# A change to a kernel

A Trainium2 kernel in raw Bass. Each change is traced through the code before it is run; then its result is given, and at the end why.

## The inputs

From the reference program:

~~~python
D_MODEL = 2048
BATCH = 1
SEQ = 256
DEPTH = 1
GLA_HEADS = 4
GLA_DK = D_MODEL // 16
GLA_DV = D_MODEL // 8
GLA_GATE_RANK = 16
GLA_GATE_TAU = 16.0
GLA_CHUNK = 64
CONV_WIDTH = 4
NSA_HEADS = 8
NSA_KV_HEADS = 2
NSA_GROUP = NSA_HEADS // NSA_KV_HEADS
NSA_HEAD_DIM = 128
CMP_BLOCK = 32
CMP_STRIDE = 16
CMP_HIDDEN = 128
SEL_BLOCK = 64
SEL_TOPK = 16
WINDOW = 512
Q_BLOCK = 128
D_FF = -(-8 * D_MODEL // (3 * 256)) * 256
EPS = 1e-6
NEG = -1e30
GLA_QK = GLA_HEADS * GLA_DK
GLA_VW = GLA_HEADS * GLA_DV
GLA_QKV = 2 * GLA_QK + GLA_VW
NSA_QW = NSA_HEADS * NSA_HEAD_DIM
NSA_KVW = NSA_KV_HEADS * NSA_HEAD_DIM
MIX_WIDTH = GLA_VW + NSA_QW
PROJ_SIZES = (GLA_QKV, GLA_GATE_RANK, GLA_VW, NSA_QW, NSA_KVW, NSA_KVW, NSA_KVW, NSA_KVW, NSA_KVW, NSA_KVW, 3 * NSA_HEADS)
PROJ_WIDTH = sum(PROJ_SIZES)
DEPTH_2 = 2
GRID_W = 64
CTX_LEN = 256
HEAD_DIM = 128
HALF_DIM = HEAD_DIM // 2
AXIS_FREQS = HEAD_DIM // 4
ROPE_THETA = 10000.0
N_HEADS_A = 8
N_KV_A = 2
N_HEADS_B = 8
N_KV_B = 2
def setup_inputs(seed=0):
    out = dict(first_inputs(seed))
    for name, value in second_inputs(seed + 1).items():
        if name != "x":
            out[name + "_2"] = value
    return out
def setup_inputs(seed=0):
    import zlib
    import numpy as np
    out = dict(_drawn_inputs(seed))
    spreads = {}
    factors = {'attn_norm_g': 4.352,
     'gla_gate_w2': 3.897,
     'gla_gate_b': 64.0,
     'gla_norm_g': 6.178,
     'nsa_q_norm_g': 8.0,
     'nsa_kc_norm_g': 46.251,
     'nsa_ks_norm_g': 8.0,
     'nsa_kw_norm_g': 8.0,
     'cmp_k_pos': 8.0,
     'ffn_norm_g': 10.877,
     'ev_pre_g_2': 3.793,
     'ev_post_g_2': 200.0,
     'ev_q_norm_2': 28.233,
     'ev_k_norm_2': 25.368,
     'ev_sink_2': 8.0,
     'od_mod_b_2': 9.674,
     'od_pre_g_2': 142.291,
     'od_post_g_2': 200.0,
     'cmp_v_pos': 8.0,
     'ev_mod_b_2': 4.012,
     'od_pool_scale_2': 22.47}
    for name, (base, spread) in spreads.items():
        noise = np.random.default_rng([zlib.crc32(name.encode()), seed]).standard_normal(out[name].shape)
        drawn = base * np.exp(spread * noise) if base else spread * noise
        out[name] = __import__('jax').numpy.asarray(drawn.astype(out[name].dtype))
    for name, factor in factors.items():
        out[name] = (out[name] * factor).astype(out[name].dtype)
    return out
~~~

## The kernel

This version passes the check below. Parts that the changes do not touch are left out, as marked.

~~~python
from contextlib import ExitStack
import numpy as np
import concourse.bass as bass
from concourse import mybir
F32 = mybir.dt.float32
F32R = mybir.dt.float32r
ACT = mybir.ActivationFunctionType
ALU = mybir.AluOpType
AX = mybir.AxisListType
P = 128
T = 256
TT = T // P
# ... lines 13 to 22 left out
FFN_TILES = 5632 // P
CHUNKS = (16, 16, 12)
assert sum(CHUNKS) == FFN_TILES
# ... lines 26 to 29 left out
STAGES = [("last", 1), ("conv", 16), ("gout", 8), ("nkv", 12), ("nq", 8), ("outg", 8), ("outn", 8),
          ("up0", 32), ("down0", 16), ("up1", 32), ("down1", 16), ("up2", 12), ("up2b", 12), ("down2", 16),
          ("ev_kv", 8), ("ev_q", 8), ("ev_q2", 8), ("ev_z", 16), ("ev_out", 16),
          ("od_u", 16), ("od_z", 16), ("pool", 4), ("od_out", 16)]
FIRST, COUNT = {}, {}
_s = 0
for _n, _c in STAGES:
    FIRST[_n], COUNT[_n] = _s, _c
# ... lines 38 to 47 left out
STORED = {n: FIRST[n] for n in FIRST}
STORED["pool"], STORED["od_z"] = FIRST["od_z"], FIRST["od_z"] + COUNT["pool"]
CMP_HALVES = 4
MOD_TILES = 96
MOD_GROUPS = {"up0": 0, "down0": 1, "up1": 2, "down1": 3, "up2": 4, "up2b": 5,
              "ev_kv": 6, "ev_q": 7, "ev_q2": 8, "ev_z": 9, "ev_out": 10, "od_z": 11}
SECOND = ("up0", "up1")
MOD_STAGES = list(MOD_GROUPS)
assert len(MOD_STAGES) == MOD_TILES // 8
def products(stage, k):
    if stage not in MOD_GROUPS:
        return ()
    n = COUNT[stage]
# ... lines 61 to 67 stand in the diff
    return sum(COUNT[n] for n in JOINT[:JOINT.index(stage)]) + k + 1
BOTH = (0, 1, 2, 3)
MOD_BANK = {"ev_kv": 4, "ev_q": 6, "ev_q2": 6, "ev_out": 7}
def mod_vecs(stage):
    return 2 if MOD_GROUPS[stage] in BOTH else 1
def mod_sums(stage, c):
    return sum(mod_vecs(n) for n in MOD_STAGES[:MOD_STAGES.index(stage)]) + c + 1
SUMS_OF = {"down0": "up0", "up1": "down0", "down1": "up1", "up2": "down1", "up2b": "up2", "down2": "up2b",
           "ev_q": "ev_kv", "ev_q2": "ev_q", "ev_z": "ev_q2", "ev_out": "ev_z"}
SUMS_STEP = {"ev_q2": 1, "ev_z": 1}
# ... lines 78 to 111 left out
def steps(eng, stage, body, first=0, last=0, splits=(), between=None):
    n = COUNT[stage]
# ... lines 114 to 163 left out
def half_width(i, s, c):
    short = c == 1 and FIRST["down2"] <= s < FIRST["down2"] + COUNT["down2"]
    return (CHUNKS[2] - 8) * P if short and isinstance(i, int) else HALF
def build(nc, x, ctx_in, w_main, w_side, cols_in, cons_in, gla_masks_in, counts_in, gate_w2_in, cmp_w2_in, out):
    stack = ExitStack()
    with stack:
        K = 1024
        sems = {}
        def S(name):
            if name not in sems:
                sems[name] = stack.enter_context(nc.semaphore(name))
            return sems[name]
# ... lines 176 to 178 left out
        RAW, HI, LO, SIDE, RES, B, A, PR, CO = (0, 16 * K, 32 * K, 48 * K, 64 * K, 80 * K, 112 * K, 144 * K, 189 * K)
# ... lines 180 to 187 left out
        b_act, a_act = ba_act[:, 0, :, :, :], ba_act[:, 1, :, :, :]
        a_hi, a_lo = a_act[:, :, 0, :], a_act[:, :, 1, :]
        b_hi, b_lo = b_act[:, :, 0, :], b_act[:, :, 1, :]
# ... lines 191 to 201 left out
        gate_w2 = small("gate_w2", [P, 512])
        cmp_w2 = small("cmp_w2", [P, 2, P])
# ... lines 204 to 226 left out
        od_rs = small("od_rs", [P, T])
# ... lines 228 to 273 left out
        c_den = at("c_den", n_small + 2208, [P, TT, 2])
        c_p = at("c_p", n_small + 2240, [P, 2, TT, 2, N_CMP])
        f_sum = at("f_sum", PR + 38 * K, [P, 2, T])
        f_sq = at("f_sq", PR + 41 * K, [P, 2, 2, T])
        up_x = at("up_x", PR + 36 * K, [P, 2, T])
        sg = at("sg", PR + 40 * K, [P, 1, T])
        gated = at("gated", PR + 41 * K, [P, 2, T])
        sq_tile = at("sq_tile", PR + 43 * K, [P, 2, T])
# ... lines 282 to 287 stand in the diff
        e_qsq = at("e_qsq", A + 24 * K, [P, 2, 2, T])
        e_rot = at("e_rot", A + 28 * K, [P, 2, 2, T])
        e_prob = at("e_prob", PR + 32 * K, [P, 2, TT, 2, T])
        e_prob_t = at("e_prob_t", A + 16 * K, [P, 2, 4, TT, P])
        od_act = at("od_act", A, [P, 16, 2, T + 2], F32R)
        u_t = at("u_t", PR + K // 2, [P, 16, T])
        f_a = at("f_a", PR + 16 * K + K // 2, [P, 4, T + 8])
        f_b = at("f_b", PR + 21 * K, [P, 4, T + 8])
        pooled = at("pooled", PR + 26 * K, [P, 16, T])
        z_act = at("z_act", PR + 26 * K, [P, 16, T])
        ps = stack.enter_context(nc.psum_tensor("ps", [P, 8, 512], F32))
# ... lines 299 to 315 left out
        halves_used = S("halves_used")
# ... lines 317 to 320 left out
        silu_ready = S("silu_ready")
# ... lines 322 to 330 left out
        def _(sp):
# ... lines 332 to 342 left out
            sp.dma_start(gate_w2[0:16, :], gate_w2_in).then_inc(S("small_in"), 16)
            sp.dma_start(cmp_w2[:, :, :], cmp_w2_in).then_inc(S("small_in"), 16)
# ... lines 345 to 348 left out
            def loads(stage):
                s0, s1 = max(FIRST[stage], 2), FIRST[stage] + COUNT[stage]
                stored = 2 * (STORED[stage] - FIRST[stage])
# ... lines 352 to 360 left out
            for stage, count in STAGES:
                if FIRST[stage] < FIRST_LAYER:
                    continue
                loads(stage)
                if stage == "down0":
                    sp.wait_ge(dve_read, dve_reads("down0"))
# ... lines 367 to 375 left out
        def _(pool):
            def side_load(i, n, free):
                if free is not None:
                    pool.wait_ge(*free)
# ... lines 380 to 426 left out
            def loads_and_low(stage):
                m0 = group_start(stage) + 2
                for k in range(16):
                    side_load(0, m0 + k + 2 * CMP_HALVES, (mods_added, m0 + k - 1))
                    pool.wait_ge(S("low_out"), low_outs(stage, k))
# ... lines 432 to 435 left out
            mod_loads(2, group_start("down0") + 2)
            loads_and_low("down0")
            mod_loads(group_start("up1") + 2, group_start("down1") + 2)
            loads_and_low("down1")
            mod_loads(group_start("up2") + 2, group_start("ev_kv") + 2)
            for k in range(16):
                add_square(1, k)
            mod_loads(group_start("ev_kv") + 2, group_start("ev_out") + 2)
            mods_and_squares(group_start("ev_out") + 2, 2)
# ... lines 445 to 448 left out
        def _(pe):
# ... lines 450 to 470 left out
            def step(stage, i, k, act, kt=16, free=None, split=None):
                width = T + 2 if stage in ("od_u", "od_z") else T
                s = FIRST[stage] + k
                par = s % 2
                if free is not None:
                    pe.wait_ge(*free)
                for c in range(2):
                    if s == 1 and c == 1:
                        pe.wait_ge(S("x_diag"), 1)
                        pe.wait_ge(S("x_fd"), 3)
                        pe.matmul(ps[:, 2, 0:T], ones, x_diag[:, :, :], start=True, stop=True).then_inc(S("x_rb"), 1)
                    pe.wait_ge(lo_ready, i * 4 + (2 * s + c + 1))
                    nb = min(8, kt - 8 * c)
                    waits = split[0] if split else None
                    if stage in JOINT:
                        mm = joint_products(par, c, par, act, c == 0, c == 1, waits)
                    else:
                        mm = half_products(ps[:, par, 0:width], c, par, range(nb), *act, 8 * c, c == 0, c == 1, waits)
                    mm.then_inc(halves_used, 1)
            def half(stage, k, c, act, cols, kts, first, last, split=None):
                slot, bank = 2 * ((FIRST[stage] + k) % 2) + c, (FIRST[stage] + k) % 2
# ... lines 492 to 500 left out
            def context_first(chain):
                s, base = FIRST["ev_kv"], dve_reads("ev_kv")
# ... lines 503 to 510 left out
                for c in range(2):
                    for k in range(2):
                        mm = half("ev_kv", k, c, b_act, x_cols, range(8), c == 0, c == 1, ("norm_lo", normed("ev", -1)))
                        if (c, k) == (1, 1):
                            mm.then_inc(halves_used, 2)
                        elif k == 0:
                            mm.then_inc(halves_used, 1)
                for k in range(2):
                    next(chain)
            def both_inputs(k, chain):
                s, bank = FIRST["ev_kv"] + k, (FIRST["ev_kv"] + k) % 2
                pe.wait_ge(dve_read, dve_reads("ev_kv") + k - 1)
                for c in range(2):
# ... lines 524 to 531 left out
                    mm.then_inc(halves_used, 1)
# ... lines 533 to 548 left out
            def run(stage, act, kt=16, split=None, summed=None, chain=None, before=None, sums=True, start=0):
                base = dve_reads(stage)
                def body(i, k):
# ... lines 552 to 555 left out
                    step(stage, i, k, act, kt, None if base + k < 2 else (dve_read, i * 2 + (base + k - 1 if k >= 2 * start else base)),
# ... lines 557 to 563 left out
                        if 0 <= c < mod_vecs(SUMS_OF[stage]):
                            sum_mods(SUMS_OF[stage], c)
                steps(pe, stage, body,
                      first=COUNT[stage] if chain is not None else 2 if split or stage in SUMS_OF else 0)
                if summed is not None and sums:
                    norm_sums(summed)
            def run_z(stage, done, act, chain=None, reads=None):
                def body(i, k):
# ... lines 572 to 580 stand in the diff
                        next(chain)
                    if stage in SUMS_OF and k == SUMS_STEP.get(stage, 0):
                        sum_mods(SUMS_OF[stage], 0)
                steps(pe, stage, body, first=COUNT[stage] if chain is not None else 2 if reads is not None else 0)
            def turn(src_ap, bank, at_col, rows=P, ncols=P, base=0):
                return pe.transpose(ps[0:ncols, bank, at_col:at_col + rows], src_ap, ident[base:base + rows, base:base + rows])
            def sum_mods(stage, c):
                g = MOD_STAGES.index(stage)
# ... lines 589 to 607 left out
            def l1_chain():
# ... lines 609 to 638 left out
                for t in range(FIRST_LAYER):
                    if t == 2:
                        pe.wait_ge(S("small_in"), 64)
                        pe.wait_ge(dve_read, 1)
                        for h in range(4):
                            mm = pe.matmul(ps[:, 2 + h // 2, (h % 2) * T:(h % 2 + 1) * T], gate_w2[0:16, h * P:(h + 1) * P],
# ... lines 645 to 709 left out
                    if t == 36:
                        pe.wait_ge(S("n_hs"), 1)
                        pe.wait_ge(S("g_yr"), 3)
                        pe.matmul(ps[:, 7, T:T + 2 * N_CMP], cmp_w2[:, 0, :], hid[:, 0:2 * N_CMP], start=True, stop=True)\
                          .then_inc(S("n_kc"), 1)
                        for kv in range(2):
                            mm = pe.matmul(ps[0:N_CMP, 4, kv * P:(kv + 1) * P],
                                           hid[:, (2 + kv) * N_CMP:(3 + kv) * N_CMP], cmp_w2[:, 1, :], start=True, stop=True)
# ... lines 718 to 795 left out
            def run_out(stage, tile0):
                for k in range(COUNT[stage]):
                    s = FIRST[stage] + k
                    pe.wait_ge(dve_read, s - 1)
                    for c in range(2):
                        pe.wait_ge(lo_ready, 2 * s + c + 1)
                        half_products(ps[:, s % 2, c * T:(c + 1) * T], c, s % 2, range(8), b_hi, b_lo, tile0, True, True)\
                            .then_inc(halves_used, 1)
                    next(chain)
            chain = l1_chain()
            run("last", (a_hi, a_lo), split=[("x_lo", 0)], chain=chain)
            run("conv", (a_hi, a_lo), chain=chain)
            for stage in ("gout", "nkv"):
                run(stage, a_act, chain=chain)
            run("nq", (a_hi, a_lo), chain=chain)
# ... lines 811 to 826 left out
            for c, n in enumerate(CHUNKS):
# ... lines 828 to 830 left out
                if c == len(CHUNKS) - 1:
                    run("up2b", a_act)
                last = c == len(CHUNKS) - 1
                run(f"down{c}", (b_hi, b_lo) if last else b_act, kt=n, split=[("gate_lo", silus)],
                    chain=ctx_chain() if last else None)
            def ev_chain():
                kv_read, q_read = dve_reads("ev_kv"), dve_reads("ev_q")
# ... lines 838 to 897 left out
                        for tt in range(TT):
                            for n in range(4):
                                mm = turn(e_prob[:, h % 2, tt, n // 2, (n % 2) * P:(n % 2 + 1) * P], 4 + tt, n * P)
                        mm.then_inc(S("ea_t"), 1)
                    yield
            chain = ev_chain()
            pe.wait_ge(S("ctx_lo"), 8)
            context_first(chain)
            for k in range(2, COUNT["ev_kv"]):
# ... lines 907 to 913 stand in the diff
                    for tt in range(TT):
                        mm = turn(res[:, f, tt * P:(tt + 1) * P], 3 + (f // 2) % 4, tt * T + (f % 2) * P)
                    if f % 2:
                        mm.then_inc(S("res_t"), 1)
            def od_first(chain):
                s = FIRST["od_u"]
                sum_mods("ev_out", 0)
                pe.wait_ge(S("ev_res"), 1)
                turn_res(0)
                for q in range(4):
                    c = q // 2
                    for k in range(2):
# ... lines 926 to 935 left out
                        if (q, k) == (3, 1):
                            mm.then_inc(halves_used, 2)
                        elif q % 2 and k == 0:
                            mm.then_inc(halves_used, 1)
# ... lines 940 to 958 left out
            run_z("od_z", 16, od_pair, reads=dve_reads("od_z") - 2)
            base = dve_reads("pool")
            for g in range(4):
                s = FIRST["pool"] + g
# ... lines 963 to 966 left out
                for c in range(2):
                    pe.wait_ge(lo_ready, 2 * s + c + 1)
                    for n in range(2):
                        mm = half_products(ps[:, bank + c, n * T:(n + 1) * T], c, par, range(4 * n, 4 * n + 4),
                                           b_hi, b_lo, 4 * g, True, True)
                    mm.then_inc(halves_used, 1)
                if g == 0:
                    sum_mods("od_z", 0)
            pe.wait_ge(silu_ready, FFN_TILES + 33)
# ... lines 976 to 988 left out
            run("od_out", b_act, split=[("gate_lo", FFN_TILES + 16)], summed="od_post", chain=out_chain(), sums=False)
# ... lines 990 to 999 left out
        def gate_silu_steps(act, stage, silus, root):
            def extra(i, k):
                s = FIRST[stage] + k
                if s == FIRST["up0"] and isinstance(i, int):
                    root("ffn", rstd[:, :])
                    act.activation(warm[:, :], ident[:, 0:2], ACT.Silu).then_inc(silu_ready, 1)
                act.wait_ge(S("gate_y"), i + (silus + k // 2 + 1))
                if k % 2 == 0:
# ... lines 1008 to 1020 stand in the diff
            def hi(i, s, halves=(0, 1)):
                for c in halves:
                    slot = 2 * (s % 2) + c
                    act.wait_ge(raw_full[slot], i * 16 + 16 * (s // 2 + 1))
                    if s >= 2:
                        act.wait_ge(halves_used, i * 4 + (2 * s + c - 3))
                    n = half_width(i, s, c)
                    act.activation(w_hi[:, slot, 0:n], raw[:, slot, 0:n], ACT.Copy).then_inc(hi_ready, 1)
            def low_half(stage, i, k, dst):
                s = FIRST[stage] + k
                act.wait_ge(halves_used, i * 4 + (2 * s + 2))
# ... lines 1032 to 1037 left out
                if stage in ("up1", "up2") and isinstance(i, int) and k < 2:
                    act.wait_ge(S("low_added"), 16 * ("up1", "up2").index(stage) + 15 + k)
                act.activation(dst(k), ps[:, s % 2, T:2 * T], ACT.Copy).then_inc(S("low_out"), 1)
            def ahead(stage, first=0, extra=None, squared=None, of=None, chain=None, gate=None, low=None, rounded=1):
                base = dve_reads(stage)
                def square(i, k):
                    act.wait_ge(dve_read, i * 2 + (base + k + 1))
                    if stage in SUM_LAST:
                        act.activation(pr[:, k, :], sum_b[:, k % 2, :], ACT.Copy, scale=gate[:, k:k + 1])
                        src = sum_b[:, k % 2:k % 2 + 1, :]
                    elif of is None:
                        src = ps[:, (FIRST[stage] + k) % 2:(FIRST[stage] + k) % 2 + 1, 0:T]
                    else:
                        src = of[:, k:k + 1, :] if isinstance(i, int) else of[:, bass.ds(i * 2 + k, 1), :]
                    if not isinstance(i, int) or k >= 2:
                        act.wait_ge(S("squares_added"), i * 2 + (square_at(squared) + k - 1))
                    act.activation(sq_tile[:, k % 2:k % 2 + 1, :], src, ACT.Square).then_inc(S("squared"), 1)
                def body(i, k):
                    if FIRST[stage] + k + 1 < STEPS and (not isinstance(i, int) or k + 1 >= rounded):
                        hi(i, FIRST[stage] + k + 1)
                    if chain is not None:
                        next(chain)
                    if extra is not None:
                        extra(i, k)
                    if stage in SUM_LAST and k:
                        square(i, k - 1)
                    if low is not None:
                        low_half(stage, i, k, low)
                    if squared is not None and stage not in SUM_LAST and k:
                        square(i, k - 1)
                if squared is not None:
                    first = 4
                if chain is not None or stage in SUM_LAST:
                    first = COUNT[stage]
                steps(act, stage, body, first=first)
                if squared is not None:
                    square(0, COUNT[stage] - 1)
# ... lines 1075 to 1080 left out
            def shift_hi(name, y, dst, shift):
                for f in range(16):
                    act.wait_ge(S("norm_y"), scaled(name, f))
                    if shift is None:
                        ins = act.activation(dst[:, f, :], y[:, f, :], ACT.Copy)
# ... lines 1086 to 1088 left out
            def x_rounded(q):
                for f in range(4 * q, 4 * q + 4):
                    act.wait_ge(S("x_fd"), f // 2 + 1)
                    act.activation(a_hi[:, f, :], res[:, f, :], ACT.Copy, scale=col("attn_g", f)).then_inc(S("x_hi"), 1)
# ... lines 1093 to 1108 left out
            def l1_chain():
                for t in range(FIRST_LAYER):
                    if t == 0:
# ... lines 1112 to 1115 left out
                        act.activation(csil[:, :, :], col("cvec", 0, 32).rearrange("p (t c) -> p t c", c=2), ACT.Silu)\
                           .then_inc(S("csil"), 1)
                    h = nsa_head(t, 4)
                    if h is not None:
                        act.wait_ge(S("at_pv"), h + 1)
                        act.activation(b_hi[:, 8 + h, :], ps[:, 7, 0:T], ACT.Copy).then_inc(S("mix_hi"), 1)
# ... lines 1122 to 1139 left out
                    if t == 9:
                        act.wait_ge(dve_read, 9)
                        act.activation(pr[:, 0:8, :], pr[:, 0:8, :], ACT.Silu).then_inc(S("g_silu"), 1)
# ... lines 1143 to 1148 left out
                    if t == 13:
                        act.wait_ge(S("g_kt"), 1)
                        act.activation(k_tok[:, :, :], ps[:, 2:4, :], ACT.Copy).then_inc(S("g_ktok"), 1)
                    if t == 17:
                        act.wait_ge(dve_read, 17)
                        act.activation(pr[:, 8:16, :], pr[:, 8:16, :], ACT.Silu).then_inc(S("g_silu"), 1)
                    if t == 18:
                        act.wait_ge(S("g_vt"), 1)
                        for tt in range(TT):
                            bank = (2, 6)[tt]
                            act.activation(v_tok[:, tt, :], ps[:, bank:bank + 2, :].rearrange("p a n -> p (a n)"), ACT.Copy)\
# ... lines 1160 to 1165 left out
                    if t == 27:
                        act.wait_ge(dve_read, 25)
                        act.activation(pr[:, GOUT:GOUT + 8, :], pr[:, GOUT:GOUT + 8, :], ACT.Silu).then_inc(S("g_silu"), 1)
# ... lines 1169 to 1171 left out
                    if 33 <= t < 37:
                        h = t - 33
                        act.wait_ge(S("g_yr"), h + 1)
                        act.activation(b_hi[:, 2 * h:2 * h + 2, :], g_y[:, h % 2, :, :], ACT.Copy).then_inc(S("g_hi"), 1)
# ... lines 1176 to 1178 left out
                    if t == 36:
                        act.wait_ge(cmp_used, 2 * CMP_HALVES)
                        act.activation(hid[:, :].rearrange("p (a b) -> p a b", a=2),
                                       ps[:, 7, 0:64].rearrange("p (a b) -> p a b", a=2)[:, :, 0:2 * N_CMP], ACT.Silu)\
# ... lines 1183 to 1188 left out
                    if t == 38:
                        act.wait_ge(S("n_vt"), 1)
                        act.activation(v_nsa[:, :, :, :], ps[:, 2:4, :].rearrange("p a (f n) -> p a f n", f=4), ACT.Copy)\
# ... lines 1192 to 1213 left out
                    if h is not None:
# ... lines 1215 to 1218 left out
                        act.activation(pt_first[:, b, :, 0:P], ps[:, 4, 0:T].rearrange("p (a n) -> p a n", a=2), ACT.Copy)
                        act.activation(pt_cmp[:, b, :], ps[0:N_CMP, 4, T:2 * T], ACT.Copy)
                        act.activation(pt_first[:, b, :, P:T], ps[:, 5, 0:T].rearrange("p (a n) -> p a n", a=2), ACT.Copy)
                        act.activation(pt_second[:, b, :, :], ps[:, 5, T:2 * T].rearrange("p (a n) -> p a n", a=2), ACT.Copy)\
# ... lines 1223 to 1235 left out
                    if t > FIRST["outn"]:
                        ffn_tiles(t - FIRST["outn"] - 1)
                    yield
            def ffn_tiles(k):
                act.wait_ge(dve_read, dve_reads("outn") + k + 1)
                for f in (2 * k, 2 * k + 1):
                    act.activation(a_hi[:, f, :], res[:, f, :], ACT.Copy, scale=col("ffn_g", f)).then_inc(S("norm_hi"), 1)
# ... lines 1243 to 1246 left out
            for stage in ("last", "conv"):
                ahead(stage, chain=chain)
            ahead("gout", chain=chain, low=lambda k: pr[:, GOUT + k, :])
            ahead("nkv", chain=chain, low=lambda k: pr[:, NKC + k, :])
            for stage in ("nq", "outg", "outn"):
                ahead(stage, chain=chain)
            ffn_tiles(7)
            def ctx_chain():
                for t in range(16):
# ... lines 1256 to 1264 left out
                    if 0 <= g < 8:
                        act.wait_ge(S("ctx_y"), g + 1)
                        act.activation(a_hi[:, 2 * g:2 * g + 2, :], ctx_y[:, g % 2, :, :], ACT.Copy)\
                           .then_inc(S("ctx_hi"), 1)
                    yield
            for c, n in enumerate(CHUNKS):
                ahead(f"up{c}", extra=gate_silu_steps(act, f"up{c}", sum(CHUNKS[:c]), root), first=2,
                      low=lambda k: up_x[:, k % 2, :])
                if c == len(CHUNKS) - 1:
                    ahead("up2b", extra=gate_silu_steps(act, "up2b", sum(CHUNKS[:c]) + 6, root),
                          low=lambda k: up_x[:, k % 2, :])
                if c < len(CHUNKS) - 1:
                    ahead(f"down{c}", first=2, low=lambda k: up_x[:, k % 2, :])
                else:
                    ahead(f"down{c}", squared="ev", of=res, chain=ctx_chain())
            hi(0, FIRST["ev_kv"] + 1)
            root("ev", rstd[:, :])
            shift_hi("ev", sq, b_hi, lambda f: mods[:, f, 0:1])
            def ev_chain():
                kv_read, q_read = dve_reads("ev_kv"), dve_reads("ev_q")
                for t in range(SLOTS):
# ... lines 1286 to 1293 left out
                    if t in (5, 9):
                        g = t // 8
                        act.wait_ge(S("e_vt"), g + 1)
                        for src in range(2):
                            t0 = 8 * src + 4 * g + 2
                            act.activation(pr[:, t0:t0 + 2, :], ps[:, 6 + src, :].rearrange("p (f t) -> p f t", f=2),
                                           ACT.Copy).then_inc(S("e_vtok"), 1)
# ... lines 1301 to 1313 left out
                    if h is not None:
# ... lines 1315 to 1317 left out
                        for tt in range(TT):
                            act.activation(e_prob_t[:, h % 2, :, tt, :], ps[:, 4 + tt, :].rearrange("p (a n) -> p a n", a=4),
                                           ACT.Copy).then_inc(S("ea_pt"), 1)
                    h = head_at(t, 4)
                    if h is not None:
                        act.wait_ge(S("ea_pv"), h + 1)
                        act.activation(pr[:, 16 + h, :], ps[:, 7, 0:T], ACT.Copy).then_inc(S("ea_out"), 1)
# ... lines 1325 to 1332 left out
                                           ACT.Exp, bias=at_nb[:, b + tt:b + tt + 1],
                                           scale=q_rs[:, tt, h:h + 1] if h < 8 else SCALE,
                                           accum_out=at_den[:, b + tt:b + tt + 1]).then_inc(S("ea_exp"), 1)
                        if h >= 8:
                            act.activation(at_sink[:, b:b + 2], at_nb[:, b:b + 2], ACT.Exp,
                                           bias=col("sink", h - 8)).then_inc(S("ea_se"), 1)
                    yield
            chain = ev_chain()
# ... lines 1341 to 1347 stand in the diff
                        act.activation(warm[:, :], ident[:, 0:2], ACT.Sqrt)
                    if t == 15:
                        hi(0, FIRST["od_u"] + 1, (0,))
                    yield
            ahead("ev_out", squared="ev_post", gate=ev_gate, chain=ev_out_chain(), low=lambda k: low_b[:, k % 2, :])
            hi(0, FIRST["od_u"] + 1, (1,))
            root_of_sums("ev_post", ps[:, 2, 0:T], rstd[:, :])
            for q in range(4):
                act.wait_ge(S("ev_res"), q + 1)
                for f in range(4 * q, 4 * q + 4):
                    act.activation(od_act[:, f, 0, 2:T + 2], res[:, f, :], ACT.Copy, scale=od_gain[:, f:f + 1])\
                       .then_inc(S("norm_hi"), 1)
                act.activation(sq2[:, 4 * q:4 * q + 4, :], res[:, 4 * q:4 * q + 4, :], ACT.Square).then_inc(S("od_sq"), 1)
            hi(0, FIRST["od_u"] + 2, (0,))
            root_of_sums("od", ps[:, 2, 0:T], od_rs[:, :])
            hi(0, FIRST["od_u"] + 2, (1,))
            hi(0, FIRST["od_u"] + 3)
            def pool_chain():
                for t in range(32):
                    if t in (3, 5, 6, 8):
                        q = (3, 5, 6, 8).index(t)
                        for g in (2 * q, 2 * q + 1):
                            act.wait_ge(S("res_t"), g + 1)
                            act.activation(res_tok[:, g, :, :], ps[:, 3 + g % 4, :].rearrange("p (a t) -> p a t", a=TT),
                                           ACT.Copy).then_inc(S("res_tok"), 1)
                    if t in POOL_DONE:
                        g = POOL_DONE.index(t)
                        act.wait_ge(S("pool_y"), g + 1)
                        act.activation(b_hi[:, 4 * g:4 * g + 4, :], pooled[:, 4 * g:4 * g + 4, :], ACT.Copy)\
                           .then_inc(S("pool_hi"), 1)
                    yield
            def u_shift(i, k):
                if k:
                    act.wait_ge(dve_read, dve_reads("od_u") + k)
                    act.activation(u_t[:, k - 1, :], u_t[:, k - 1, :], ACT.Identity, bias=od_shift[:, k - 1:k])\
# ... lines 1383 to 1389 stand in the diff
            ahead("od_u", extra=u_shift, chain=chain, rounded=4)
            u_shift(0, COUNT["od_u"])
            act.activation(warm[:, :], ident[:, 0:2], ACT.Silu)
            ahead("od_z", extra=z_silu, chain=chain)
            z_silu(0, COUNT["od_z"])
            for g in range(4):
                hi(0, FIRST["pool"] + g + 1)
                for n in range(0, 4, 2):
                    act.wait_ge(S("od_y"), 4 * g + n + 2)
                    act.activation(b_hi[:, 4 * g + n:4 * g + n + 2, :], pr[:, 4 * g + n:4 * g + n + 2, :], ACT.Copy)\
                       .then_inc(S("od_hi"), 1)
            def out_chain():
                for t in range(16):
                    g = t // 2 - 2
                    if t % 2 == 0 and g in KEPT:
                        act.wait_ge(S("y_t"), 2 * g + 2)
                        act.activation(y_tok[:, g, :, :], ps[:, turned_bank(g), :].rearrange("p (a t) -> p a t", a=TT),
                                       ACT.Copy).then_inc(S("y_tok"), 1)
# ... lines 1408 to 1410 left out
            ahead("od_out", squared="od_post", gate=od_gate, chain=out_chain(), low=lambda k: low_b[:, k % 2, :])
            root_of_sums("od_post", ps[:, 2, 0:TT], o_rs[:, :])
        @block.vector
        def _(dve):
# ... lines 1415 to 1451 left out
            def reading(stage, read, first=0, chain=None, after=None, rounded=1):
                def body(i, k):
                    s = FIRST[stage] + k
                    if stage == "ev_q":
                        next(chain)
                    if s + 1 < STEPS and (not isinstance(i, int) or k + 1 >= rounded):
                        lo(i, s + 1)
                    if stage in ("ev_kv", "ev_q2", "ev_z"):
                        next(chain)
                    if stage in SUMS_OF and isinstance(i, int):
                        c = k - SUMS_STEP.get(stage, 0) - 1
                        if 0 <= c < mod_vecs(SUMS_OF[stage]):
                            read_mods(SUMS_OF[stage], c)
                    if chain is not None:
                        next(chain)
                    if isinstance(i, int) or k < DT:
                        for m in products(stage, k):
                            add_mod(stage, i, m)
                    if read is not None:
                        dve.wait_ge(halves_used, i * 4 + (2 * s + 2))
                        read(i, k, s % 2)
                grouped = stage in MOD_GROUPS
                if grouped:
                    first = COUNT[stage] if COUNT[stage] != DT else max(first, 3)
                steps(dve, stage, body, first=COUNT[stage] if chain is not None else first)
                if after is not None:
                    after()
            def tile(t, i, k):
                return t[:, k:k + 1, :] if isinstance(i, int) else t[:, bass.ds(i * 2 + k, 1), :]
            def psum_tile(bank):
                return ps[:, bank:bank + 1, 0:T]
# ... lines 1483 to 1515 left out
            def x_rest(g):
                for f in range(2 * g, 2 * g + 2):
                    dve.wait_ge(S("x_hi"), f + 1)
                    dve.scalar_tensor_tensor(out=a_lo[:, f, :], in0=res[:, f, :], scalar=col("attn_g", f),
                                             in1=a_hi[:, f, :].bitcast(F32), op0=ALU.mult, op1=ALU.subtract)\
# ... lines 1521 to 1566 left out
            def sum_read(stage, t0):
                def read(i, k, bank):
                    dve.wait_ge(S("low_out"), low_outs(stage, k))
                    y = pr[:, t0 + k:t0 + k + 1, :]
                    dve.tensor_tensor(y, psum_tile(bank), y, ALU.add).then_inc(dve_read, 1)
                return read
            def gated_read(gate):
                def read(i, k, bank):
                    g = gate[:, k:k + 1] if isinstance(i, int) else gate[:, bass.ds(i * 2 + k, 1)]
                    dve.tensor_scalar(tile(pr, i, k), psum_tile(bank), g, None, ALU.mult).then_inc(dve_read, 1)
                return read
            def both_read(stage, name):
                def read(i, k, bank):
                    dve.wait_ge(S("low_out"), low_outs(stage, k))
                    if k >= 2:
                        dve.wait_ge(S("squared"), square_at(name) + k - 1)
                    dve.tensor_tensor(sum_b[:, k % 2:k % 2 + 1, :], psum_tile(bank), low_b[:, k % 2:k % 2 + 1, :], ALU.add)\
                       .then_inc(dve_read, 1)
                return read
            def od_read(dst, at, done):
                def read(i, k, bank):
                    b = 5 + k if dst is u_t and k < 2 else bank
                    dve.tensor_tensor(dst[:, k, :], ps[:, b, 2:T + 2], od_rs[:, :], ALU.mult)
                    dve.tensor_copy(od_shift[:, at + k:at + k + 1], ps[:, b, 0:1]).then_inc(done, 1)
                return read
            def scaled_sum_read(stage, t0):
                def read(i, k, bank):
                    dve.wait_ge(S("low_out"), low_outs(stage, k))
                    y = pr[:, t0 + k:t0 + k + 1, :]
                    then(dve.tensor_tensor(y, psum_tile(bank), y, ALU.add))
                    dve.tensor_tensor(y, y, rstd_row, ALU.mult).then_inc(dve_read, 1)
                return read
            def scaled_read(t0):
                def read(i, k, bank):
                    dve.tensor_tensor(tile(pr, i, k + t0), psum_tile(bank), rstd_row, ALU.mult).then_inc(dve_read, 1)
                return read
            flat = "p a t -> p (a t)"
            def l1_chain():
# ... lines 1605 to 1650 left out
                for t in range(FIRST_LAYER):
# ... lines 1652 to 1715 left out
                    if 34 <= t < 38:
                        h = t - 34
                        dve.wait_ge(S("g_hi"), h + 1)
                        dve.tensor_tensor(b_lo[:, 2 * h:2 * h + 2, :], g_y[:, h % 2, :, :],
                                          b_hi[:, 2 * h:2 * h + 2, :].bitcast(F32), ALU.subtract).then_inc(S("g_out"), 1)
# ... lines 1721 to 1838 left out
                    if h is not None:
                        dve.wait_ge(S("mix_hi"), h + 1)
                        dve.tensor_tensor(b_lo[:, 8 + h, :], ps[:, 7, 0:T], b_hi[:, 8 + h, :].bitcast(F32), ALU.subtract)\
# ... lines 1842 to 1844 left out
            reading("last", scaled_read(LAST), chain=chain)
            reading("conv", conv_read, chain=chain)
            reading("gout", scaled_sum_read("gout", GOUT), chain=chain)
            reading("nkv", scaled_sum_read("nkv", NKC), chain=chain)
            reading("nq", scaled_read(NQ), chain=chain)
            def add_res(stage):
                def read(i, k, bank):
                    if stage in LOW_ADDED:
                        dve.wait_ge(S("low_out"), i * 2 + low_outs(stage, k))
                    dve.tensor_tensor(tile(res, i, k), psum_tile(bank), tile(res, i, k), ALU.add).then_inc(dve_read, 1)
                return read
            def ffn_rest(i, k):
# ... lines 1857 to 1859 left out
                dve.scalar_tensor_tensor(out=tile(a_lo, i, k), in0=tile(res, i, k), scalar=gain,
                                         in1=tile(a_hi, i, k).bitcast(F32), op0=ALU.mult, op1=ALU.subtract)\
# ... lines 1862 to 1875 left out
            reading("outg", out_read(True), chain=chain)
            reading("outn", out_read(False), chain=chain, after=ffn_last)
            dve.memset(x_part[:, :, :], 0.0).then_inc(S("gate_y"), 1)
            gate_hi = S("gate_hi")
            def split_out(i, per, n, other, dst_k, dst=(b_hi, b_lo)):
                y = gated[:, dst_k % per:dst_k % per + 1, :]
                dve.wait_ge(silu_ready, i * per + (n + 2))
                dve.tensor_tensor(y, other, sg[:, 0:1, :], ALU.mult).then_inc(S("gate_y"), 1)
                dve.wait_ge(S("gate_y"), i * per + (n + 2))
# ... lines 1885 to 1889 left out
            def ctx_chain():
                for t in range(16):
# ... lines 1892 to 1923 left out
                    if 0 <= g < 8:
                        dve.wait_ge(S("ctx_hi"), g + 1)
                        dve.tensor_tensor(a_lo[:, 2 * g:2 * g + 2, :], ctx_y[:, g % 2, :, :],
                                          a_hi[:, 2 * g:2 * g + 2, :].bitcast(F32), ALU.subtract).then_inc(S("ctx_lo"), 1)
                    yield
            for c, n in enumerate(CHUNKS):
                done = sum(CHUNKS[:c])
                for name, tile0 in ((f"up{c}", 0), ("up2b", 6)):
                    if name == "up2b" and c < len(CHUNKS) - 1:
                        continue
                    def up_read(i, k, bank, name=name, done=done, tile0=tile0):
                        if name == "up0" and k == 0 and isinstance(i, int):
                            mean_to_rstd("ffn", ps[:, 2, 0:T], rstd[:, :], D)
                        y = up_x[:, k % 2:k % 2 + 1, :]
                        dve.wait_ge(S("low_out"), low_outs(name, k))
                        then(dve.tensor_tensor(y, psum_tile(bank), y, ALU.add))
                        dve.tensor_tensor(y, y, rstd_row, ALU.mult).then_inc(dve_read, 1)
                        if k % 2:
                            dve.wait_ge(dve_read, i * 2 + (dve_reads(name) + k + 1))
                            split_out(i, 1, done + tile0 + k // 2, up_x[:, 1:2, :], tile0 + k // 2)
                    reading(name, up_read)
                if c:
                    dve.wait_ge(S("low_added"), 16 * c)
                reading(f"down{c}", add_res(f"down{c}"), chain=ctx_chain() if c == len(CHUNKS) - 1 else None)
            lo(0, FIRST["ev_kv"] + 1)
            norm("ev", res, sq, lambda f: ev_gain[:, f, 0:1], lambda f: mods[:, f, 0:1], b_hi, b_lo)
            def kv_read(i, k, bank):
                dve.tensor_copy(pr[:, k:k + 9:8, :], ps[:, bank, :].rearrange("p (a t) -> p a t", a=2)).then_inc(dve_read, 1)
            def ev_chain():
# ... lines 1953 to 1971 left out
                for t in range(SLOTS):
# ... lines 1973 to 2016 left out
                    if j is not None:
                        if j < 4:
                            dve.wait_ge(S("e_qsqr"), j + 1)
                        rope(2 + j, 16 + 2 * j, dve_reads("ev_q") + 2 * j + 2, e_rot[:, j % 2, :, :], j < 4)
# ... lines 2021 to 2038 left out
                    yield
            chain = ev_chain()
            reading("ev_kv", kv_read, chain=chain, rounded=2)
            reading("ev_q", sum_read("ev_q", 16), chain=chain)
            reading("ev_q2", sum_read("ev_q2", 24), chain=chain)
            def z_read(done, k0, dst):
                def read(i, k, bank):
                    other = tile(pr, i, k + k0)
# ... lines 2047 to 2053 stand in the diff
            dve.scalar_tensor_tensor(out=od_gain[:, :], in0=mods[:, 64:80, 0], scalar=1.0,
                                     in1=col("od_pre", 0, 16), op0=ALU.add, op1=ALU.mult)
            shift = mods[:, 48:64, 0:1].to_broadcast([P, 16, 2])
            then(dve.tensor_copy(od_act[:, :, 0, 0:2], shift))
            dve.tensor_tensor(od_act[:, :, 1, 0:2], shift, od_act[:, :, 0, 0:2].bitcast(F32), ALU.subtract)
            one_over("ev_post", rstd[:, :])
            def scale_post(q):
                part = slice(4 * q, 4 * q + 4)
                dve.tensor_tensor(sq2[:, part, :], pr[:, part, :], cbc(rstd[:, :], 4), ALU.mult).then_inc(S("ev_post_y"), 1)
# ... lines 2063 to 2074 left out
            for q in range(4):
                add_post(q)
                if q == 2:
                    lo(0, FIRST["od_u"] + 1, (1,))
# ... lines 2079 to 2081 left out
            lo(0, FIRST["od_u"] + 2, (0,))
            read_mods("ev_out")
            one_over("od", od_rs[:, :])
            lo(0, FIRST["od_u"] + 2, (1,))
            lo(0, FIRST["od_u"] + 3)
# ... lines 2087 to 2103 left out
            def pool_chain():
                for t in range(32):
# ... lines 2106 to 2108 left out
                    if t - 1 in POOL_DONE:
                        g = POOL_DONE.index(t - 1)
                        dve.wait_ge(S("pool_hi"), g + 1)
                        dve.tensor_tensor(b_lo[:, 4 * g:4 * g + 4, :], pooled[:, 4 * g:4 * g + 4, :],
                                          b_hi[:, 4 * g:4 * g + 4, :].bitcast(F32), ALU.subtract).then_inc(S("pool_lo"), 1)
# ... lines 2114 to 2116 left out
            reading("od_u", od_read(u_t, 0, dve_read), chain=chain, rounded=4)
            reading("od_z", od_read(z_act, 16, S("z_sum")), chain=chain)
            def od_rest(g):
                for n in range(0, 4, 2):
                    f = slice(4 * g + n, 4 * g + n + 2)
                    dve.wait_ge(S("od_hi"), 2 * g + n // 2 + 1)
                    dve.tensor_tensor(b_lo[:, f, :], pr[:, f, :], b_hi[:, f, :].bitcast(F32), ALU.subtract)\
                       .then_inc(S("gate_lo"), 2)
            for g in range(4):
                s = FIRST["pool"] + g
                lo(0, s + 1)
                dve.wait_ge(halves_used, 2 * s + 2)
                dve.wait_ge(silu_ready, FFN_TILES + 17 + 4 * (g + 1))
# ... lines 2130 to 2140 left out
            reading("od_out", both_read("od_out", "od_post"), first=COUNT["od_out"])
# ... lines 2142 to 2192 left out
def _pack(a):
# ... lines 2194 to 2196 left out
    gout = w[:, 2064:3088]
# ... lines 2198 to 2202 left out
    parts = [_tiles(np.concatenate([gla, gout, nq, ks, kw, kc, vc, vs, vw, last], axis=1)),
# ... lines 2204 to 2240 left out
    cmp_w2 = np.stack([np.asarray(a["cmp_k_w2"])[0], np.asarray(a["cmp_v_w2"])[0]], axis=1)
    return {
        "x_in": np.asarray(a["x"])[0], "ctx_tok": np.asarray(a["ctx_2"])[0], "w_main": w_main, "w_side": w_side,
        "cols_in": cols, "cons_in": cons, "masks_in": masks, "counts_tab": counts,
        "gate_w2_in": np.asarray(a["gla_gate_w2"])[0], "cmp_w2_in": cmp_w2,
# ... lines 2246 to 2257 left out
~~~

## The check

Each version is built for the chip and then run in the instruction-level simulator with its race detector on. The run must end, and the outputs must be finite and agree with the reference within bounds. A version can fail by a data race, a semaphore race, a deadlock, NaN or inf, wrong values, a read of memory that it has not written, or a refusal by the build. The simulator fills memory that was never written with NaN and refuses most reads of bytes that still belong to an earlier tile.

## Change 1, to the kernel above

~~~diff
--- before.py
+++ after.py
@@ -61,7 +61,7 @@
     if stage in SECOND:
         return (k // 2,) if k % 2 else ()
     return range(DT * k // n, DT * (k + 1) // n)
-JOINT = ("gout", "nkv", "up0", "down0", "up1", "down1", "up2", "up2b", "ev_q", "ev_q2", "ev_out", "od_out")
+JOINT = ("gout", "nkv", "up0", "down0", "up1", "down1", "up2", "up2b", "ev_q", "ev_q2", "ev_z", "ev_out", "od_out")
 LOW_ADDED = ("down0", "down1")
 SUM_LAST = ("ev_out", "od_out")
 def low_outs(stage, k):
@@ -282,6 +282,8 @@
         sq_sum = at("sq_sum", PR + 40 * K, [P, T])
         low_b = at("low_b", PR + 36 * K, [P, 2, T])
         sum_b = at("sum_b", PR + 38 * K, [P, 2, T])
+        sum_z = (od_rs[:, :], cmp_w2[:, :, :].rearrange("p a t -> p (a t)"))
+        low_z = gate_w2[:, :].rearrange("p (a t) -> p a t", a=2)
         e_ksq = at("e_ksq", PR + 16 * K, [P, 4, T])
         e_krs = at("e_krs", PR + 20 * K, [P, 4, T])
         e_krot = at("e_krot", PR + 24 * K, [P, 2, 2, T])
@@ -572,9 +574,9 @@
                     if reads is not None and isinstance(i, int) and k < 2:
                         pe.wait_ge(dve_read, reads + k + 1)
                     if stage == "ev_z":
-                        step(stage, i, k, act, free=(silu_ready, i * 2 + (FFN_TILES + done + k)))
+                        step(stage, i, k, act, free=(S("z_sum"), k - 1) if k >= 2 else None)
                     elif reads is None or k >= 2 or not isinstance(i, int):
-                        step(stage, i, k, act, free=(S("z_sum"), i * 2 + (k - 1)))
+                        step(stage, i, k, act, free=(S("z_sum"), i * 2 + (COUNT["ev_z"] + k - 1)))
                     else:
                         step(stage, i, k, act)
                     if chain is not None:
@@ -907,7 +909,7 @@
                 both_inputs(k, chain)
             run("ev_q", b_act, chain=chain)
             run("ev_q2", b_act, chain=chain)
-            run_z("ev_z", 0, (b_hi, b_lo), chain=chain)
+            run_z("ev_z", 0, b_act, chain=chain)
             run("ev_out", a_act, split=[("gate_lo", FFN_TILES)], summed="ev_post")
             def turn_res(q):
                 for f in range(4 * q, 4 * q + 4):
@@ -1008,13 +1010,6 @@
                     return
                 act.wait_ge(dve_read, i * 2 + (dve_reads(stage) + k))
                 act.activation(sg[:, 0, :], up_x[:, 0, :], ACT.Silu).then_inc(silu_ready, 1)
-            return extra
-        def z_silu_steps(act, stage, done):
-            def extra(i, k):
-                s = FIRST[stage] + k
-                act.wait_ge(halves_used, i * 4 + (2 * s + 2))
-                act.wait_ge(S("gate_y"), i * 2 + (FFN_TILES + done + k + 1))
-                act.activation(sg[:, 0, :], ps[:, s % 2, 0:T], ACT.Silu).then_inc(silu_ready, 1)
             return extra
         @block.scalar
         def _(act):
@@ -1341,7 +1336,19 @@
             ahead("ev_kv", chain=chain, rounded=2)
             ahead("ev_q", chain=chain, low=lambda k: pr[:, 16 + k, :])
             ahead("ev_q2", chain=chain, low=lambda k: pr[:, 24 + k, :])
-            ahead("ev_z", extra=z_silu_steps(act, "ev_z", 0), chain=chain)
+            def ev_z_silu(k):
+                act.wait_ge(S("z_sum"), k + 1)
+                act.wait_ge(S("gate_y"), FFN_TILES + k + 1)
+                act.activation(sg[:, 0, :], sum_z[k % 2], ACT.Silu).then_inc(silu_ready, 1)
+            def ev_z_low(i, k):
+                act.wait_ge(halves_used, 2 * (FIRST["ev_z"] + k) + 2)
+                if k >= 2:
+                    act.wait_ge(S("z_sum"), k - 1)
+                act.activation(low_z[:, k % 2, :], ps[:, (FIRST["ev_z"] + k) % 2, T:2 * T], ACT.Copy).then_inc(S("low_out"), 1)
+                if k:
+                    ev_z_silu(k - 1)
+            ahead("ev_z", extra=ev_z_low, chain=chain)
+            ev_z_silu(COUNT["ev_z"] - 1)
             def ev_out_chain():
                 for t in range(16):
                     if t == 10:
@@ -1383,7 +1390,7 @@
                        .then_inc(S("u_ready"), 1)
             def z_silu(i, k):
                 if k:
-                    act.wait_ge(S("z_sum"), k)
+                    act.wait_ge(S("z_sum"), COUNT["ev_z"] + k)
                     act.activation(z_act[:, k - 1, :], z_act[:, k - 1, :], ACT.Silu, bias=od_shift[:, 15 + k:16 + k])\
                        .then_inc(silu_ready, 1)
             chain = pool_chain()
@@ -2047,7 +2054,15 @@
                     dve.wait_ge(S("ea_out"), k + 1)
                     split_out(i, 2, FFN_TILES + done + k, other, k, dst)
                 return read
-            reading("ev_z", z_read(0, 16, (a_hi, a_lo)), chain=chain)
+            gated_z = z_read(0, 16, (a_hi, a_lo))
+            def z_sum_read(i, k, bank):
+                dve.wait_ge(S("low_out"), low_outs("ev_z", k))
+                dve.tensor_tensor(sum_z[k % 2], ps[:, bank, 0:T], low_z[:, k % 2, :], ALU.add)\
+                   .then_inc(S("z_sum"), 1)
+                if k:
+                    gated_z(i, k - 1, None)
+            reading("ev_z", z_sum_read, chain=chain)
+            gated_z(0, COUNT["ev_z"] - 1, None)
             reading("ev_out", both_read("ev_out", "ev_post"), first=COUNT["ev_out"])
             lo(0, FIRST["od_u"] + 1, (0,))
             dve.wait_ge(S("mods_read"), MOD_STAGES.index("ev_z") + 1)
~~~

### Trace

1. The diff, hunk by hunk.
   - `JOINT` gains `"ev_z"` between `ev_q2` and `ev_out`, so `step` takes `joint_products` for it and `low_outs` moves for later stages.
   - New names: `sum_z` is `od_rs` and a flat view of `cmp_w2`; `low_z` is `gate_w2` as [P, 2, 256].
   - PE `run_z`: ev_z is freed by `z_sum` at k-1 instead of `silu_ready`; od_z waits gain `COUNT["ev_z"]` = 16.
   - PE passes `b_act` to ev_z.
   - `z_silu_steps` is removed.
   - ACT gets `ev_z_low` and `ev_z_silu`, with one silu after the stage.
   - ACT `z_silu` waits 16 + k.
   - DVE gets `z_sum_read`, with `gated_z` one step late and one call after the stage.

2. Step numbers. Summing STAGES gives ev_kv 197, ev_q 205, ev_q2 213, ev_z 221, ev_out 237, od_u 253. ev_z uses banks 1, 0, 1, ... from k=0. Its `halves_used` target is 2s+2: 444 at k=0, 474 at k=15.

3. Does `low_out` count correctly? The JOINT stages before ev_z sum to 8+12+32+16+32+16+12+12+8+8 = 156. `low_outs("ev_z", k)` is 157 to 172. ev_z adds 16 increments through `.then_inc(S("low_out"), 1)`, one per k, so ev_out begins at 173. The pool waits for down0 and down1 use earlier sums and do not move. All increments come from ACT. Closed.

4. Operand legality. `sum_z[0]` is `od_rs[:, :]`, [128, 256]. `sum_z[1]` is [P, 2, P] flattened to 256. `low_z[:, k % 2, :]` is 256 wide. All come from `small(name, shape)` with no dtype argument, the same form as `od_rs`, which DVE uses as fp32. The DVE add has one PSUM input, `ps[:, bank, 0:T]`, within the Trainium skill's PSUM page, which allows a Vector instruction at most one PSUM tensor input. ACT copies PSUM into SBUF. All are 2-D of equal width.

5. Are the borrowed bytes dead and written before they are read? `gate_w2` is last read by PE at t == 2, `cmp_w2` at t == 36, both below s = 61. ev_z is at s = 221, far behind many cross-engine waits. `od_rs` is next written by `root_of_sums("od", ...)` on ACT after ev_out, and read in od_u. The last ev_z use of `od_rs` is silu(14), on ACT; `gated_z(14)` on DVE waits for it through `silu_ready`, and ACT waits for later DVE increments in ev_out before that write. Only partitions 0:16 of `gate_w2` were loaded, but ACT writes `low_z` over all 128 before DVE reads it. Closed.

6. k=0. PE writes bank 1, now all 512 columns. ACT `ev_z_low(0)` waits 444, copies the upper half to `low_z[0]`, `low_out` = 157. DVE waits 444 and 157, writes `sum_z[0]`, `z_sum` = 1. DVE reads the bank only after ACT's read ended, so there is no bank collision.

7. k=1. PE fills bank 0. ACT copies to `low_z[1]`, then silu(0): `z_sum` >= 1, `gate_y` >= 45. The memset and 44 FFN splits give 45, so `sg` is free; `silu_ready` goes 45 to 46. DVE makes `sum_z[1]`, then `gated_z(0)` waits `ea_out` 1 and `silu_ready` >= 44+0+2 = 46. It sets `gate_y` to 46, the value it then waits for.

8. k=2 and a middle trip, k=8. PE at k=8 waits `z_sum` >= 7, i.e. sum(6), the previous reader of bank (229 % 2) = 1. sum(6) itself waited for low(6), so both halves are free. ACT low(8) waits `z_sum` >= 7 before overwriting `low_z[0]`: sum(6) has read it. DVE sum(8) overwrites `sum_z[0]`: did silu(6) finish? `gated_z(6)` ran in DVE body 7 and waited `silu_ready` >= 52, which silu(6) gives. Closed. k=2 has the same shape: PE waits 1, ACT waits 1, DVE has passed `gated_z(0)`.

9. `sg` between ACT and DVE: silu(k) waits `gate_y` >= 45+k, meaning `gated_z(k-1)` has consumed `sg`. `split_out` waits 46+k for silu(k). One-to-one, no overwrite.

10. First two banks. ev_z k=0 and 1 get `free=None`. The old targets, `silu_ready` 44 and 45, were already met, so nothing real was removed. Bank 1's previous user is s=219 (ev_q2 k=6), but now the upper half matters too. `sum_read` waited that step's `low_out` before reading the lower half, and `lo(221)` is issued in DVE body 220, after it. PE waits `lo_ready` for 221. DVE is strict FIFO in the Trainium skill's engine pages, and the kernel counts on a later increment covering an earlier DVE op (`od_read` increments only on its second instruction). s=222 is covered by `lo(222)` in the same way.

11. Leaving the stage. ev_out k=0 (s=237) reuses bank 1 of ev_z k=14; `lo(237)` is issued in DVE body 15, behind sum(14), which is behind low(14). s=238 waits `lo(238)`, issued after sum(15) and `gated_z(15)`. The `gate_lo` waits from `FFN_TILES` still find 16 splits. Closed.

12. Deadlock. In body k PE needs sum(k-2) and `lo` from DVE body k-1. ACT needs PE step k, sum(k-2) for low, then sum(k-1) and `gated_z(k-2)`, these two in DVE body k-1. DVE needs PE step k, low(k), and silu(k-1), which ACT issues after low(k) without needing sum(k) or `gated_z(k-1)` of DVE body k. The tail: ACT silu(15) needs sum(15) and `gated_z(14)`, both in DVE body 15; DVE `gated_z(15)` needs silu(15) and `ea_out` 16. No cycle. The chain advances in the same places as before.

13. Does the delayed `gated_z` disturb shared memory? Tiles a_8 to a_11 overlay `e_prob_t` (A+16K to A+24K), and the tiles from 12 overlay `e_qsq` and `e_rot`. The writes now come after PE step k+1 rather than step k, so they move later against the attention's last reads. No reader is waiting earlier than `gate_lo`. Closed.

14. The upper halves of banks 0 and 1. The printed chain lines use banks 4, 5, 6 and 7, and printed `MOD_BANK` entries are 4, 6 and 7. ev_q and ev_q2, running the same chain, already fill all 512 columns of banks 0 and 1. Some chain lines are left out; no printed line puts a tenant there.

15. Values. `b_act` is the pair view of `b_hi` and `b_lo`, the old operands. The joint form puts the weights' product with the low half in T:2T and the sum is added on DVE, as for ev_q. PSUM flags: `c == 0` starts, `c == 1` stops, over one whole bank with no other open group.

16. `z_sum` afterwards. ev_z leaves 16. od_z PE k=2 waits 16+1 = 17, the first od_z read; the looped form is i*2 + 16 + k-1. ACT waits 16+k for index k-1. No printed waiter keeps the old base, and `silu_ready` totals (FFN+17, FFN+33) are unchanged.

17. Weighing: the riskiest new access is the overwrite of `sum_z[k % 2]`, closed by `gated_z(i, k - 1, None)` waiting for the silu of k-2 one body earlier. The PSUM handover into ev_z and out of it rests on `lo_ready` and DVE's in-order queue. No fault follows from the printed lines; what remains is an unseen use of the borrowed tiles or the bank halves. The forecast is a pass.

Verdict before the run: it passes the check (chance of passing: 88 in 100).

### Result

The version passed the check. It also gave the right result on a Trainium2 chip.

## Why change 1 passed

A near version failed with a data race:

~~~text
RaceCondition: Single-core race (core 0)
WRITE(low_b_141) without proper synchronization with prior op WRITE(e_prob_148) which is DVE instruction #1701, but this WRITE is only synchronized with DVE instructions through #1694.
Prior Instruction I-17334 : DVE TensorScalarPtr wait:S[dve_link]>=279 out=[dt.float32@e_prob_148_set+1024:[[2048, 128], [1, 512]]] in=[dt.float32@e_prob_148_set+1024:[[2048, 128], [1, 512]], dt.float32@at_coef_74_set+2:[[16, 128], [1, 1]]] op0=AluOpType.mult reverse0=False op1=AluOpType.bypass reverse1=False apply_transpose=False is_tensor_scalar_addr=False is_scalar_tensor_tensor=False is_tensor_tensor_scan=False negate_second_output=False 
[cut]
~~~

From that version to this one:

~~~diff
--- before.py
+++ after.py
@@ -283,4 +283,6 @@
         low_b = at("low_b", PR + 36 * K, [P, 2, T])
         sum_b = at("sum_b", PR + 38 * K, [P, 2, T])
+        sum_z = (od_rs[:, :], cmp_w2[:, :, :].rearrange("p a t -> p (a t)"))
+        low_z = gate_w2[:, :].rearrange("p (a t) -> p a t", a=2)
         e_ksq = at("e_ksq", PR + 16 * K, [P, 4, T])
         e_krs = at("e_krs", PR + 20 * K, [P, 4, T])
@@ -1338,10 +1340,10 @@
                 act.wait_ge(S("z_sum"), k + 1)
                 act.wait_ge(S("gate_y"), FFN_TILES + k + 1)
-                act.activation(sg[:, 0, :], sum_b[:, k % 2, :], ACT.Silu).then_inc(silu_ready, 1)
+                act.activation(sg[:, 0, :], sum_z[k % 2], ACT.Silu).then_inc(silu_ready, 1)
             def ev_z_low(i, k):
                 act.wait_ge(halves_used, 2 * (FIRST["ev_z"] + k) + 2)
                 if k >= 2:
                     act.wait_ge(S("z_sum"), k - 1)
-                act.activation(low_b[:, k % 2, :], ps[:, (FIRST["ev_z"] + k) % 2, T:2 * T], ACT.Copy).then_inc(S("low_out"), 1)
+                act.activation(low_z[:, k % 2, :], ps[:, (FIRST["ev_z"] + k) % 2, T:2 * T], ACT.Copy).then_inc(S("low_out"), 1)
                 if k:
                     ev_z_silu(k - 1)
@@ -2056,5 +2058,5 @@
             def z_sum_read(i, k, bank):
                 dve.wait_ge(S("low_out"), low_outs("ev_z", k))
-                dve.tensor_tensor(sum_b[:, k % 2:k % 2 + 1, :], psum_tile(bank), low_b[:, k % 2:k % 2 + 1, :], ALU.add)\
+                dve.tensor_tensor(sum_z[k % 2], ps[:, bank, 0:T], low_z[:, k % 2, :], ALU.add)\
                    .then_inc(S("z_sum"), 1)
                 if k:
~~~

The easiest place to break is where ev_z keeps its double-buffered halves while `ev_chain` still runs. `e_prob` starts at `PR + 32 * K` and holds 8 KiB per partition, so its odd-head half covers PR+36K to PR+40K: exactly `low_b` and `sum_b`. The near version put ev_z's halves there. Its message pairs a write of `low_b` with an earlier DVE multiply that writes `e_prob_148_set+1024`, 512 elements. At 4 bytes each, 1024 elements are 4 KiB, which is PR+36K, the first byte of `low_b`. The unordered write is likely the `ev_z_low` copy on ACT. At k=0 it has no `z_sum` wait, and its `halves_used` wait does not cover that chain instruction (#1701, against synchronization through #1694).

This version uses `low_z = gate_w2[...]` and `sum_z = (od_rs[:, :], cmp_w2[...])`. The printed readers of the two weights are the PE matmuls at `t == 2` and `t == 36`, and `od_rs` is next written by `root_of_sums("od", ...)` after ev_out. Within ev_z, `gated_z(i, k - 1, None)` keeps `sum_z` from being overwritten before its silu. The deciding rule, from the code's addresses and the message: a write over aliased bytes must be ordered after the previous write.

The trace in hindsight. The forecast was right. Step 5 decided it: the borrowed tiles are dead in ev_z, so the chain never touches them. Steps 6 to 9 close reuse inside the stage. Step 13 is false at the tail: "The writes now come after PE step k+1 rather than step k" fails for k=15, where the call after the stage follows PE step 15; the conclusion stands.
Recounted and true: 156 and 157 to 172, targets 444 and 474, `silu_ready` 46 and 52, `z_sum` 17.
The trace never compared `low_b` or `sum_b` with `e_prob`, so it missed why these tiles were chosen. Steps 14 and 15 rested partly on left-out chain lines and the body of `joint_products`; the pass settles those doubts for the simulator, and the chip run gave the right result.

To carry over. When a stage that runs beside a chain gets new scratch tiles, compute their byte ranges against every tile the chain still reads or writes, and check that the stage's waits cover those reads and writes or that the tiles chosen are dead.
